# A change to a kernel

A Trainium2 kernel in raw Bass. Each change is traced through the code before it is run; then its result is given, and at the end why.

## The inputs

From the reference program:

~~~python
D_MODEL = 1024
BATCH = 1
SEQ = 256
DEPTH = 2
DEC_BATCH = 1
DEC_SEQ = 64
PAST_LEN = 128
CHUNK = 64
WINDOW = 128
HEAD_DIM = 64
SWA_HEADS = 8
SWA_KV_HEADS = 2
FOX_HEADS = 8
D_FF = 2816
CONV_W = 3
ROPE_THETA = 10000.0
Q_BLOCK = 128
LN_EPS = 1e-5
NEG = -1e30
ALPHA = (2.0 * DEPTH) ** 0.25
BETA = (8.0 * DEPTH) ** -0.25
SWA_Q = SWA_HEADS * HEAD_DIM
SWA_KV = SWA_KV_HEADS * HEAD_DIM
FOX_W = FOX_HEADS * HEAD_DIM
SIZES = [SWA_Q, SWA_KV, SWA_KV, FOX_W, FOX_W, FOX_W, FOX_HEADS, D_MODEL, D_MODEL]
SPLIT_AT = [int(v) for v in np.cumsum(SIZES)[:-1]]
D_IN = int(sum(SIZES))
V_COLS = [(SWA_Q + SWA_KV, SWA_Q + 2 * SWA_KV), (SWA_Q + 2 * SWA_KV + 2 * FOX_W, SWA_Q + 2 * SWA_KV + 3 * FOX_W)]
SCALE = HEAD_DIM ** -0.5
kernel_name = 'hybrid_swa_sink_fox_convffn_stream_step'
_drawn_inputs = setup_inputs
def setup_inputs(seed: int = 0) -> dict:
    key = jax.random.key(seed)
    ks = jax.random.split(key, 32)
    f32 = jnp.float32
    nrm = lambda k, shape, s: jax.random.normal(k, shape, f32) * s
    swa_rows = min(WINDOW, PAST_LEN)
    col_scale = jnp.ones((D_IN,), f32)
    for lo, hi in V_COLS:
        col_scale = col_scale.at[lo:hi].set(BETA)
    return {
        'x_prompt': nrm(ks[0], (BATCH, SEQ, D_MODEL), 1.0),
        'x_sample': nrm(ks[1], (DEC_BATCH, DEC_SEQ, D_MODEL), 1.0),
        'cache_swa_k': nrm(ks[2], (DEPTH, DEC_BATCH, swa_rows, SWA_KV_HEADS, HEAD_DIM), 1.0),
        'cache_swa_v': nrm(ks[3], (DEPTH, DEC_BATCH, swa_rows, SWA_KV_HEADS, HEAD_DIM), 1.0),
        'cache_fox_k': nrm(ks[4], (DEPTH, DEC_BATCH, PAST_LEN, FOX_HEADS, HEAD_DIM), 1.0),
        'cache_fox_v': nrm(ks[5], (DEPTH, DEC_BATCH, PAST_LEN, FOX_HEADS, HEAD_DIM), 1.0),
        'cache_fox_logf': jax.nn.log_sigmoid(1.0 + nrm(ks[6], (DEPTH, DEC_BATCH, PAST_LEN, FOX_HEADS), 1.0)),
        'state_conv': nrm(ks[7], (DEPTH, DEC_BATCH, CONV_W - 1, D_FF), 1.0),
        'w_in': nrm(ks[8], (DEPTH, D_MODEL, D_IN), D_MODEL ** -0.5) * col_scale,
        'b_f': 1.0 + nrm(ks[9], (DEPTH, FOX_HEADS), 0.1),
        'attn_sink': nrm(ks[10], (DEPTH, SWA_HEADS), 0.1),
        'w_pa': nrm(ks[11], (DEPTH, SWA_Q, D_MODEL), SWA_Q ** -0.5),
        'w_pb': nrm(ks[12], (DEPTH, FOX_W, D_MODEL), FOX_W ** -0.5),
        'w_o': nrm(ks[13], (DEPTH, D_MODEL, D_MODEL), D_MODEL ** -0.5) * BETA,
        'ln1_g': 1.0 + nrm(ks[14], (DEPTH, D_MODEL), 0.02),
        'ln1_b': nrm(ks[15], (DEPTH, D_MODEL), 0.02),
        'w_gate': nrm(ks[16], (DEPTH, D_MODEL, D_FF), D_MODEL ** -0.5),
        'w_up': nrm(ks[17], (DEPTH, D_MODEL, D_FF), D_MODEL ** -0.5) * BETA,
        'conv_w': nrm(ks[18], (DEPTH, CONV_W, D_FF), CONV_W ** -0.5),
        'conv_b': nrm(ks[19], (DEPTH, D_FF), 0.01),
        'w_down': nrm(ks[20], (DEPTH, D_FF, D_MODEL), D_FF ** -0.5) * BETA,
        'ln2_g': 1.0 + nrm(ks[21], (DEPTH, D_MODEL), 0.02),
        'ln2_b': nrm(ks[22], (DEPTH, D_MODEL), 0.02),
    }
def setup_inputs(seed=0):
    import zlib
    import numpy as np
    out = dict(_drawn_inputs(seed))
    spreads = {}
    factors = {'cache_fox_k': 4.098,
     'cache_fox_v': 2.743,
     'cache_fox_logf': 8.0,
     'state_conv': 3.173,
     'attn_sink': 64.0,
     'conv_b': 35.562}
    for name, (base, spread) in spreads.items():
        noise = np.random.default_rng([zlib.crc32(name.encode()), seed]).standard_normal(out[name].shape)
        drawn = base * np.exp(spread * noise) if base else spread * noise
        out[name] = __import__('jax').numpy.asarray(drawn.astype(out[name].dtype))
    for name, factor in factors.items():
        out[name] = (out[name] * factor).astype(out[name].dtype)
    return out
~~~

## The kernel

This version passes the check below. Parts that the changes do not touch are left out, as marked.

~~~python
from contextlib import ExitStack
import numpy as np
import concourse.bass as bass
from concourse import mybir
P = 128
F32, F32R, BF16 = mybir.dt.float32, mybir.dt.float32r, mybir.dt.bfloat16
ALU = mybir.AluOpType
ACT = mybir.ActivationFunctionType
AX = mybir.AxisListType
DM, TP, TS, DEPTH, PAST = 1024, 256, 64, 2, 128
HD, DFF, CONV = 64, 2816, 3
CHUNK = 64
# ... lines 13 to 15 left out
PART = (256 + 64) // 4
NEG = -1e30
THETA = 10000.0
TOK = TP + TS
KC = DM // P
FT = DFF // P
KEYS = TOK + PAST
KV = 10
NH = 8
PAIRS = 8
# ... lines 26 to 34 left out
SLOTS = 4
# ... lines 36 to 55 left out
AT = {u[:2] + ((u[2],) if u[0] == "down" else ()): n for n, u in enumerate(UNITS) if u}
GROUP = 3
# ... lines 58 to 63 left out
for _u in UNITS:
    if _u is None:
        continue
    if _u[0] == "pab":
        TILES += [("pa", _u[1]), ("pb", _u[1])]
# ... lines 69 to 75 stand in the diff
    kind, i = tile
    return AT[("pab", i)] if kind in ("pa", "pb") else AT[("down", i, 2)] if kind == "down" else AT[tile]
# ... lines 78 to 84 stand in the diff
at_unit(6, "logf", 0)
# ... lines 86 to 97 stand in the diff
    at_unit(_a, "soften", _p)
    at_unit(_a + 2, "turn", _p)
    at_unit(_a + 3, "values", _p)
for _k in range(2):
    at_unit(10 + 3 * _k, "sums", _k)
at_unit(AT[("pab", 2)], "root", 0)
at_unit(AT[("down", 0, 2)], "root", 1)
at_unit(AT[("wo", 1)], "shift", 0)
at_unit(AT[("down", 1, 2)], "shift", 1)
NORM_UNITS = [AT[("wo", KC - 1)], AT[("down", KC - 1, 2)]]
# ... lines 108 to 114 stand in the diff
for _u in range(TOP, NU):
    for _s, _i in SCHEDULE.get(_u, []):
# ... lines 117 to 126 stand in the diff
    USES.append(None)
# ... lines 128 to 136 stand in the diff
    f[:, CF_MEAN:CF_MEAN + P] = 1.0 / DM
    half = HD // 2
    inv = (1.0 / (np.float32(THETA) ** (np.arange(half, dtype=np.float32) / np.float32(half)))).astype(np.float32)
    pos = np.concatenate([np.arange(TP), PAST + np.arange(TS)]).astype(np.float32)
# ... lines 141 to 147 left out
    back = 2 * CHUNK
# ... lines 149 to 155 left out
def build(nc, A, O):
    (y_prompt, y_sample, p_swa_k, p_swa_v, p_fox_k, p_fox_v, p_logf, p_conv,
     s_swa_k, s_swa_v, s_fox_k, s_fox_v, s_logf, s_conv) = O
    with ExitStack() as ctx:
        def sb(name, shape, dt=F32):
            return ctx.enter_context(nc.sbuf_tensor(name, shape, dt))
        def sem(name):
            return ctx.enter_context(nc.semaphore(name))
# ... lines 164 to 178 left out
        kT = within("kT", 3 * PAIRS * TOK, [P, 5, KEYS])
        kv = within("kv", 3 * PAIRS * TOK + 5 * KEYS, [P, 3, KV * P])
# ... lines 181 to 195 left out
        logf = sb("logf", [NH, TOK])
# ... lines 197 to 201 left out
        logf_t = sb("logf_t", [P, 3, NH])
        stage = sb("stage", [P, 2, TP + P])
# ... lines 204 to 210 left out
        rden = sb("rden", [P, PAIRS, 5])
        EXT = TOK + 4
# ... lines 213 to 218 stand in the diff
        swapped = probs[:, 1, :].rearrange("p (k t) -> p k t", t=TOK)
        vectors = probs[:].rearrange("p a b -> p (a b)").rearrange("p (k t) -> p k t", t=TOK)
        shift, sum_q, sum_sq, mean_q, mean_sq, spread = [vectors[:, k, :] for k in range(6)]
        part_sq, part_rstd = mean_sq[:, 0:PART], roped_b[:, 0:PART]
        part_spread = spread[:, 0:PART]
# ... lines 224 to 230 left out
        g_halves = conv[:].rearrange("p a b -> p (a b)")[:, 0:DM // 2]
        b_halves = a_ext[:].rearrange("p a b -> p (a b)")[:, 0:DM // 2]
        mean_c, spread_c, rstd_c, offset_c = [sb(f"column{k}", [P, 3]) for k in range(4)]
        mean_p, msq_p, var_p = mean_q[0:96, 0:P], mean_sq[0:96, 0:P], spread[0:96, 0:P]
        bank = [ctx.enter_context(nc.psum_tensor(f"bank{i}", [P, 512], F32)) for i in range(8)]
        id32 = cf[:, CF_ID:CF_ID + P]
        mean_w = cf[:, CF_MEAN:CF_MEAN + P]
# ... lines 238 to 243 stand in the diff
        tables_in, forget_in = sem("tables_in"), sem("forget_in")
        matrices_in = sem("matrices_in")
# ... lines 246 to 252 left out
        copied = sem("copied")
        a_gated, b_gated = sem("a_gated"), sem("b_gated")
        spare_done = sem("spare_done")
        logf_turned = sem("logf_turned")
        x_hi_made, x_split = sem("x_hi_made"), sem("x_split")
        z_begun = sem("z_begun")
        z_ready, log_ready, logf_ready, f_ready = sem("z_ready"), sem("log_ready"), sem("logf_ready"), sem("f_ready")
        roped = sem("roped")
        kv_turned, keys_turned = sem("kv_turned"), sem("keys_turned")
# ... lines 262 to 274 left out
        history_set, conv_begun, conv_done = sem("history_set"), sem("conv_begun"), sem("conv_done")
        gelu_done, h_ready, h_hi_made, h_split = sem("gelu_done"), sem("h_ready"), sem("h_hi_made"), sem("h_split")
        tail_copied, tails_turned = sem("tail_copied"), sem("tails_turned")
# ... lines 278 to 282 left out
        rows_free = sem("rows_free")
        kv_stored, logf_stored, conv_stored, stored = (sem("kv_stored"), sem("logf_stored"), sem("conv_stored"),
# ... lines 285 to 288 left out
        def n(l, k, per):
            return l * per + k
        def unit_n(l, u):
# ... lines 292 to 305 stand in the diff
                    "o": (o_split, n(l, i + 1, PAIRS) + 1), "shift": (shift_ready, n(l, i + 1, 2)),
                    "mean": (mean_copied, n(l, i + 1, 2)), "part": (mean_squared, n(l, i + 1, 2)),
                    "square": (var_ready, n(l, i + 1, 2))}[kind]
        def tile_released(l, tile):
            kind, i = tile
# ... lines 311 to 316 stand in the diff
        landed_at = []
        for u in range(NU):
# ... lines 319 to 322 left out
        COLUMNS = slice(P, P + 3)
        Y_PARTS = [(0, 0), (1, 0), (2, 0), (2, 1), (0, 1), (1, 1)]
        Y_BANKS = [bank[6], bank[7], bank[0], bank[1], bank[2], bank[3]]
        Y_SAMPLE, Y_PROMPT = [2, 3], [0, 1, 4, 5]
        def y_half(k):
            half = Y_PARTS[k][1]
            return slice(half * DM // 2, (half + 1) * DM // 2)
        def y_place(k):
# ... lines 331 to 338 stand in the diff
            kind, _, c = UNITS[u]
            return (DOWN_CHUNKS[c][1] - DOWN_CHUNKS[c][0] if kind == "down" else KC) * P
        def small_inputs(queue, l):
            def load(dst, src):
                queue.dma_start(dst, src).then_inc(inputs_in[l], 16)
            load(logf_c[:], A["past_logf"][l])
            load(b_f[:], A["b_f"][l].rearrange("(h a) -> h a", a=1))
            load(sinks[:], A["attn_sink"][l].rearrange("(a h) -> a h", a=1).to_broadcast([P, NH]))
        def kept_inputs(queue, l):
            queue.dma_start(kT[:, :, TOK:KEYS], A["past_keys"][l].rearrange("p (t k) -> p t k", t=5))\
                .then_inc(kept_in[l], 16)
            queue.dma_start(par[:], A["params"][l]).then_inc(kept_in[l], 16)
# ... lines 351 to 354 left out
        GROUPS = [(0, 0, P), (0, P, TP), (1, 0, P), (1, P, TP), (2, 0, TS + PAST)]
        IN_ORDER = [4, 0, 1, 2, 3]
        @block.sync
        def _(sp):
# ... lines 359 to 364 left out
            def cached_values(l):
                for cols, name in ((slice(0, P), "cache_swa_v"), (slice(P, 5 * P), "cache_fox_v")):
                    sp.dma_start(vcache[:, cols], A[name][l, 0].rearrange("t h d -> t (h d)")).then_inc(vcache_in, 16)
# ... lines 368 to 393 left out
        def _(pool):
            def passed(wait_sem, value):
                pool.wait_ge(wait_sem, value)
                pool.sem_inc(gate_pass, 1)
# ... lines 398 to 404 left out
            nc.gpsimd.tensor_copy(cb[:], cb_wide).then_inc(masks_ready, 1)
            for l in range(DEPTH):
# ... lines 407 to 426 stand in the diff
                        pool.dma_start(out[:, 3 * P * hd:3 * P * (hd + 1)],
                                       f_rows[l, at + hd:at + hd + 1, 0:3 * P].to_broadcast([P, 3 * P])).then_inc(bias_in[p % 2], 16)
                        pool.dma_start(out[hd * TS:(hd + 1) * TS, 6 * P:],
                                       f_rows[l, at + hd:at + hd + 1, 3 * P:].to_broadcast([TS, TS + PAST])).then_inc(bias_in[p % 2], 16)
                def hide(p):
                    out = bias[:, p % 2, :]
                    pool.wait_ge(bias_in[p % 2], 64 * n(l, (p - 4) // 2 + 1, 2))
                    for hd in range(2):
                        part = out[:, 3 * P * hd:3 * P * (hd + 1)]
# ... lines 436 to 441 stand in the diff
                spread_forget(4)
# ... lines 443 to 458 stand in the diff
                               tails_t[2 * FT:4 * FT, :]).then_inc(conv_stored, 16)
                passed(logf_stored, 32 * n(l, 1, 1))
                passed(conv_stored, 32 * n(l, 1, 1))
                pool.sem_inc(rows_free, 1)
            last = DEPTH - 1
            passed(h_split, n(last, FT, FT))
            for src, row, halves in (("ln2_g", g_row, g_halves), ("ln2_b", b_row, b_halves)):
# ... lines 466 to 471 left out
            pool.wait_ge(kv_stored, 16 * STORES_KV * DEPTH)
            pool.wait_ge(logf_stored, 32 * DEPTH)
            pool.wait_ge(conv_stored, 32 * DEPTH)
            pool.wait_ge(stored, 32 * DEPTH)
        @block.tensor
        def _(pe):
            def claim(l, key):
                at = USE[key]
                back = at - 4
                while back >= 0 and USES[back] is None:
                    back -= 4
                if back >= 0:
                    pe.wait_ge(*released(l, USES[back]))
                elif l > 0:
                    last = len(USES) - 4 + at
                    while USES[last] is None:
                        last -= 4
                    pe.wait_ge(*released(l - 1, USES[last]))
                return bank[4 + at % 4]
            def claim_tile(l, tile):
                at = TILE[tile]
# ... lines 493 to 495 left out
            def products(out, slot, n_chunks, hi, lo, k0, begin, end, ready=None, c0=0):
                for c in range(n_chunks):
# ... lines 498 to 502 left out
                    mm = pe.matmul(out, wl, hi[:, k0 + c, :], start=False, stop=end and c == n_chunks - 1)
                return mm
            def group(l, u0, count):
# ... lines 506 to 510 left out
                for c in range(KC):
# ... lines 512 to 521 left out
                    for k, out in enumerate(outs):
                        mm = pe.matmul(out, w_hi[:, (u0 + k) % SLOTS, c, :], act_lo[:, c, :], start=False,
# ... lines 524 to 526 left out
            def unit(l, u):
# ... lines 528 to 536 left out
                if kind == "pab":
                    for part, k0 in (("pa", 0), ("pb", 4)):
                        out = claim_tile(l, (part, i))
                        mm = products(out[:, 0:TOK], slot, 4, o_hi, o_lo, k0, True, True, ready, c0=k0)
                elif kind == "down":
                    k0, k1 = DOWN_CHUNKS[c]
                    out = claim_tile(l, ("down", i)) if c == 0 else bank[TILE[("down", i)] % 4]
                    mm = products(out[:, 0:TOK], slot, k1 - k0, h_hi, h_lo, k0, c == 0, c == 2, ready)
                else:
                    out = claim_tile(l, (kind, i))
                    mm = products(out[:, 0:TOK], slot, KC, act_hi, act_lo, 0, True, True, ready)
                mm.then_inc(unit_used, credit(u))
            def done(mm):
                mm.then_inc(spare_done, 1)
            def turned(out, src):
                rows, cols = src.shape
                if cols == P:
                    return pe.transpose(out, src, id32[0:rows, 0:rows])
                return pe.matmul(out, src, id32[0:rows, 0:rows], start=True, stop=True)
            def settled():
                pe.sem_inc(gate_pass, 1)
            def step(l, kind, i):
                if kind == "params":
                    if l > 0:
                        spread_rstd(l - 1, 1)
                elif kind == "forget":
                    pe.wait_ge(forget_in, 16)
                    b = claim(l, ("forget", 0))
                    settled()
                    for c in range(KC):
                        g = c % 4
# ... lines 568 to 597 stand in the diff
                    pe.wait_ge(probs_ready, n(l, i + 1, PAIRS))
                    pr = probs[:, i % 2, :]
                    for hd in range(2):
                        b = claim(l, (f"t{hd}", i))
                        for k in range(3):
                            c0 = 3 * P * hd + k * P
                            mm = turned(b[:, k * P:(k + 1) * P], pr[:, c0:c0 + P])
# ... lines 605 to 616 left out
                elif kind == "norm":
# ... lines 618 to 623 left out
                    def by_part(out, src, start):
                        for g in range(4):
                            mm = pe.matmul(out[32 * g:32 * (g + 1), 0:PART], mean_w[:, 0:32],
# ... lines 627 to 640 left out
            def last_norm():
                l, i = DEPTH - 1, 1
                def part_sums(out, src, first):
                    for t in range(3):
                        c0 = t * P if t < 2 else TOK - P
                        mm = pe.matmul(out[32 * t:32 * (t + 1), 0:P], mean_w[:, 0:32], src[:, c0:c0 + P], start=first,
# ... lines 647 to 653 left out
                def turn_part(k, chunks=range(KC // 2)):
                    t, half = Y_PARTS[k]
                    c0 = t * P if t < 2 else TP - half * TS
                    for c in chunks:
                        at = (half * KC // 2 + c) * TOK + c0
                        mm = turned(Y_BANKS[k][:, c * P:(c + 1) * P], flat[:, at:at + P])
# ... lines 660 to 684 left out
            def spread_rstd(l, i):
                pe.wait_ge(rstd_ready, n(l, i + 1, 2))
                out = rstd_bank(i)
                for g in range(4):
                    mm = pe.matmul(out[:, g * PART:(g + 1) * PART], id32[:, 32 * g:32 * g + 1].to_broadcast([P, P]),
                                   part_rstd, start=True, stop=True)
                mm.then_inc(rstd_spread, 1)
            def scores(l, p):
                fox = p >= 4
                pe.wait_ge(kept_in[l], 16 * LANDED_KEPT)
                if fox:
                    pe.wait_ge(copied, n(l, COPIED[("qb", p - 4)], N_COPIED))
                else:
                    pe.wait_ge(roped, n(l, p + 2, 5))
# ... lines 699 to 701 left out
                for hd in range(2):
                    mm = pe.matmul(b[hd * HD:(hd + 1) * HD, 0:TS + PAST], q_alone[:, p % 4, hd, :], k[:, TP:KEYS],
# ... lines 704 to 709 left out
                for hd, b in enumerate(outs):
                    rows = slice(hd * HD, (hd + 1) * HD)
                    pe.matmul(b[:, 0:P], qT[rows, p, 0:P], k[rows, 0:P], start=True, stop=False)
                for hd, b in enumerate(outs):
                    rows = slice(hd * HD, (hd + 1) * HD)
                    mm = pe.matmul(b[:, P:3 * P], qT[rows, p, P:TP], k[rows, 0:TP], start=False, stop=True)
                    done(mm)
# ... lines 717 to 723 stand in the diff
                settled()
                f = 6 + p - 4 if fox else 1
                sample = P
                steps = [(lambda v, vc: kv[:, 0, v], lambda hd: probs_t[:, hd, 0:2 * P], 0, TP, True, False),
                         (lambda v, vc: kv[:, 1, v], lambda hd: probs_t[:, hd, 2 * P:3 * P], P, TP, False, True),
                         (lambda v, vc: vcache[:, vc], lambda hd: probs_t[:, 2, hd * TS:(hd + 1) * TS], TP, TOK, False,
# ... lines 730 to 732 left out
                for values_of, probs_of, c0, c1, start, stop in steps:
                    for hd in range(2):
                        v = slice(f * P + hd * HD, f * P + (hd + 1) * HD)
                        rows = slice(hd * HD, (hd + 1) * HD)
                        vc = slice((p - 3) * P + hd * HD, (p - 3) * P + (hd + 1) * HD) if fox else rows
                        mm = pe.matmul(b[rows, c0:c1], values_of(v, vc), probs_of(hd), start=start, stop=stop,
# ... lines 739 to 759 left out
        def _(act):
            sc = nc.scalar
            chain = [0]
            def link(ins):
                chain[0] += 1
                ins.then_inc(act_chain, 1)
# ... lines 766 to 774 left out
            def tile_wait(l, tile):
                act.wait_ge(unit_used, SLOTS + unit_n(l, last_unit(tile) + 1))
                return bank[TILE[tile] % 4]
            def after(l, u):
                kind, i, c = UNITS[u]
                if kind in ("qa", "qb"):
                    b = tile_wait(l, (kind, i))
                    if kind == "qa":
                        swap(l, i + 1, b, SCALE)
                    if kind == "qb":
                        for hd in range(2):
                            rows = slice(hd * HD, (hd + 1) * HD)
                            sc.activation(q_alone[rows, i, hd, :], b[rows, TP:TOK], ACT.Copy, scale=SCALE)
                    sc.activation(qT[:, i + (4 if kind == "qb" else 0), :], b[:, 0:TOK], ACT.Copy,
                                  scale=SCALE).then_inc(copied, 1)
# ... lines 790 to 811 stand in the diff
                    sc.copy(e[:, 2:2 + TP], b[:, 0:TP])
                    sc.copy(e[:, 4 + TP:4 + TOK], b[:, TP:TOK]).then_inc(copied, 1)
                    act.wait_ge(copied, n(l, COPIED[("gate", i)], N_COPIED))
                    act.wait_ge(history_set, n(l, i + 1, FT))
                    sc.activation(conv[:, i % 2, :], e[:, 2:4 + TOK], ACT.Identity,
# ... lines 817 to 820 left out
                elif kind == "up":
                    act.wait_ge(conv_done, n(l, i + 1, FT))
                    sc.activation(conv[:, i % 2, :], conv[:, i % 2, :], ACT.Gelu_apprx_tanh).then_inc(gelu_done, 1)
# ... lines 824 to 827 left out
            def swap(l, i, b, scale):
                if i >= 3:
                    act.wait_ge(roped, n(l, i - 2, 5))
                for p0 in range(0, P, HD // 2):
                    other = p0 + HD // 2 if p0 % HD == 0 else p0 - HD // 2
                    sc.activation(swapped[p0:p0 + HD // 2, i % 3, :], b[other:other + HD // 2, 0:TOK], ACT.Copy,
                                  scale=scale)
            def merged_hi(l, i):
                act.wait_ge(m_ready, n(l, i + 1, KC))
                sc.activation(act_hi[:, i, :], merged_a[:, i % 2, :], ACT.Copy, scale=0.5).then_inc(m_hi_made, 1)
            def square(l, norm, o):
                for k in range(FROM_SHIFTED) if o == FROM_SHIFTED - 1 else (o,) if o >= FROM_SHIFTED else ():
# ... lines 840 to 843 left out
                    sc.activation(gates[:, KC + k, :], gates[:, k, :], ACT.Square).then_inc(squared, 1)
            def h_part(l, j):
                act.wait_ge(h_ready, n(l, j + 1, FT))
# ... lines 847 to 857 stand in the diff
                    act.wait_ge(spare_done, v)
                    act.wait_ge(inputs_in[l], 16 * LANDED_INPUTS)
                    sc.activation(fz[:], b[0:NH, 0:TOK], ACT.Identity, bias=b_f[:])
                    sc.copy(fe[:], b[32:32 + NH, 0:TOK]).then_inc(z_begun, 1)
                elif kind == "logf":
                    act.wait_ge(z_ready, n(l, 1, 1))
                    link(sc.activation(fe[:], fz[:], ACT.Abs))
                    link(sc.activation(fe[:], fe[:], ACT.Exp, scale=-1.0))
                    sc.activation(fe[:], fe[:], ACT.Ln, bias=1.0).then_inc(log_ready, 1)
                elif kind == "scores":
                    pr = probs[:, i % 2, :]
                    for n_done, g in enumerate(IN_ORDER):
                        key, c0, w = GROUPS[g]
                        act.wait_ge(masked, n(l, 5 * i + n_done + 1, 5 * PAIRS))
                        part = pr[:, 3 * P * key + c0:3 * P * key + c0 + w]
                        ins = sc.activation(part, part, ACT.Exp, bias=nmax[:, i, g:g + 1], scale=-1.0,
                                            accum_out=den[:, i, g:g + 1])
                        if g in (1, 3, 4):
                            ins.then_inc(exp_done, 1)
                    if i < 4:
                        act.wait_ge(sink_ready, n(l, i + 1, 4))
                        sc.activation(sink_e[:, i, :], sink_e[:, i, :], ACT.Exp).then_inc(sink_done, 1)
                elif kind == "turn":
                    if i > 0:
                        act.wait_ge(spare_done, spare(l, ("o", i - 1))[1])
                    b, v = spare(l, ("t0", i))
                    act.wait_ge(spare_done, v)
                    sc.copy(probs_t[:, 0, :], b[:, 0:3 * P]).then_inc(turned_act, 1)
                    b, v = spare(l, ("t2", i))
                    act.wait_ge(spare_done, v)
                    sc.copy(probs_t[:, 2, 0:2 * P], b[:, 0:2 * P]).then_inc(turned_act, 1)
                elif kind == "values":
                    b, v = spare(l, ("o", i))
                    act.wait_ge(spare_done, v)
                    sc.copy(o_hi[:, i, :], b[:, 0:TOK]).then_inc(o_hi_made, 1)
                elif kind == "shift":
                    b, v = spare(l, ("shift", i))
                    act.wait_ge(spare_done, v)
                    sc.activation(shift, b[:, 0:TOK], ACT.Copy, scale=float(KC)).then_inc(shift_ready, 1)
# ... lines 897 to 900 left out
                elif kind == "norm":
# ... lines 902 to 904 left out
                    sc.activation(part_sq, part[:, 0:PART], ACT.Square).then_inc(mean_squared, 1)
                    act.wait_ge(var_ready, n(l, i + 1, 2))
                    sc.activation(part_spread, part_spread, ACT.Sqrt, bias=eps_t[:]).then_inc(spread_ready, 1)
                    b, v = spare(l, ("mean", i))
                    act.wait_ge(spare_done, v)
                    sc.copy(mean_q, b[:, 0:TOK]).then_inc(mean_copied, 1)
                    g0, b0 = (P_LN1G, P_LN1B) if i == 0 else (P_LN2G, P_LN2B)
                    def affine(out, o):
                        return sc.activation(out, gates[:, KC + o, :], ACT.Identity, bias=par[:, b0 + o:b0 + o + 1],
                                             scale=par[:, g0 + o:g0 + o + 1])
                    def split_tiles():
                        for o in range(KC):
                            act.wait_ge(scaled, n(l, KC * i + o + 1, 2 * KC))
                            if o > 0:
                                affine(xT[:, o, :], o)
# ... lines 920 to 929 stand in the diff
            def last_norm():
                act.wait_ge(mean_copied, n(DEPTH - 1, 2, 2))
                sc.activation(msq_p, mean_p, ACT.Square).then_inc(mean_squared, 1)
                act.wait_ge(spread_turned, 1)
                sc.activation(spread_c[:], SQUARE_BANK[:, COLUMNS], ACT.Sqrt, bias=eps_t[:]).then_inc(spread_ready, 1)
                act.wait_ge(y_begun, 1)
                for k in Y_SAMPLE:
                    rows = slice(TS * Y_PARTS[k][1], TS * (Y_PARTS[k][1] + 1))
                    act.wait_ge(y_turned, k + 1)
                    sc.activation(y_samples[rows, :], Y_BANKS[k][rows, :], ACT.Identity, bias=offset_c[rows, 2:3],
                                  scale=rstd_c[rows, 2:3]).then_inc(y_scaled, 1)
            def first_hi_parts(c):
                act.wait_ge(x_in[c], 16)
                sc.copy(act_hi[:, c, :], xT[:, c, :]).then_inc(x_hi_made, 1)
                act.wait_ge(first_in[c], 16)
                ins = sc.copy(w_hi[:, 0:GROUP, c, :], raw[:, 0:GROUP, c * P:(c + 1) * P])
                if c < KC - 1:
                    ins.then_inc(first_hi, 1)
                else:
                    ins.then_inc(hi_made, GROUP)
# ... lines 950 to 975 left out
            for half in range(2):
                act.dma_start(y_sample[0][:, half * DM // 2:(half + 1) * DM // 2],
                              y_samples[half * TS:(half + 1) * TS, :]).then_inc(y_stored, 16)
        @block.vector
        def _(dve):
            ve = nc.vector
            chain = [0]
            def link(ins):
                chain[0] += 1
                ins.then_inc(dve_chain, 1)
# ... lines 986 to 993 left out
            def tile_wait(l, tile):
                dve.wait_ge(unit_used, SLOTS + unit_n(l, last_unit(tile) + 1))
                return bank[TILE[tile] % 4]
            def after(l, u):
                kind, i, c = UNITS[u]
                if kind == "pab":
                    b = tile_wait(l, ("pa", i))
                    dve.wait_ge(copied, n(l, COPIED[("gb", i)], N_COPIED))
# ... lines 1002 to 1005 left out
                    b = tile_wait(l, ("pb", i))
                    gb = gates[:, KC + i, :]
                    ve.scalar_tensor_tensor(gb, gb, 1.0, b[:, 0:TOK], ALU.add, ALU.mult).then_inc(b_gated, 1)
                    dve.wait_ge(b_gated, n(l, i + 1, KC))
# ... lines 1010 to 1020 stand in the diff
                    dve.wait_ge(conv_begun, n(l, i + 1, FT))
                    for s, last in ((0, TP), (1, TOK + 2)):
                        ve.tensor_copy(tails[:].rearrange("p (s r j) -> p s r j", s=2, r=2)[:, s, :, i],
# ... lines 1024 to 1030 left out
                elif kind == "up":
                    b = tile_wait(l, ("up", i))
# ... lines 1033 to 1085 left out
            def step(l, kind, i):
# ... lines 1087 to 1093 left out
                elif kind == "forget":
                    b, _ = spare(l, ("forget", 0))
                    dve.wait_ge(z_begun, n(l, 1, 1))
                    link(ve.tensor_tensor(fz[:], fz[:], fe[:], ALU.add))
                    link(ve.tensor_tensor(fz[:], fz[:], b[64:64 + NH, 0:TOK], ALU.add))
# ... lines 1099 to 1104 stand in the diff
                    if l > 0:
                        dve.wait_ge(bias_ready, 4 * l)
                    cache0 = P + TOK
                    link(ve.tensor_tensor_scan(fsum[:, P:P + TP], ones8[:], logf[:, 0:TP], 0.0, ALU.mult, ALU.add))
                    link(ve.tensor_tensor_scan(fsum[:, cache0:NF], ones8[:, 0:PAST], logf_c[:], 0.0, ALU.mult,
                                               ALU.add))
                elif kind == "sums" and i == 1:
                    cache0 = P + TOK
# ... lines 1113 to 1124 stand in the diff
                    dve.wait_ge(copied, n(l, COPIED[("ka", 0) if i == 0 else ("qa", i - 1)], N_COPIED))
                    if i > 0:
                        dve.wait_ge(roped, n(l, i, 5))
# ... lines 1128 to 1130 left out
                    if i > 0:
                        for hd in range(2):
                            rows = slice(hd * HD, (hd + 1) * HD)
# ... lines 1134 to 1146 stand in the diff
                        dve.wait_ge(spare_done, spare(l, ("t2", i - 2))[1])
                    if i >= 4:
                        dve.wait_ge(bias_ready, n(l, i - 3, 4))
                    for g in IN_ORDER:
                        key, c0, w = GROUPS[g]
                        b, v = spare(l, (f"s{key}", i))
                        if g in (0, 2, 4):
                            dve.wait_ge(spare_done, v)
# ... lines 1155 to 1164 left out
                elif kind == "soften":
# ... lines 1166 to 1170 left out
                    for g, (key, c0, w) in enumerate(GROUPS):
                        pr = probs[:, i % 2, 3 * P * key + c0:3 * P * key + c0 + w]
                        ins = ve.tensor_scalar(pr, pr, rden[:, i, g:g + 1], None, ALU.mult)
                    ins.then_inc(probs_ready, 1)
                elif kind == "turn":
                    if i > 0:
                        dve.wait_ge(spare_done, spare(l, ("o", i - 1))[1])
# ... lines 1178 to 1347 left out
    keys = np.concatenate([np.asarray(inputs[k])[:, 0].reshape(DEPTH, PAST, -1) for k in ("cache_swa_k", "cache_fox_k")],
                          axis=2)
    rows = [np.asarray(inputs[k]).reshape(DEPTH, -1, P)
            for k in ("state_conv", "conv_w", "conv_b", "ln1_g", "ln1_b", "ln2_g", "ln2_b")]
# ... lines 1352 to 1379 left out
~~~

## The check

Each version is built for the chip and then run in the instruction-level simulator with its race detector on. The run must end, and the outputs must be finite and agree with the reference within bounds. A version can fail by a data race, a semaphore race, a deadlock, NaN or inf, wrong values, a read of memory that it has not written, or a refusal by the build. The simulator fills memory that was never written with NaN and refuses most reads of bytes that still belong to an earlier tile. The race detector takes semaphore waits and drains, with what follows from them, as order. Queue order serves between TensorE's matmuls and transposes, except in the row-tile case below; on another engine it does not order a compute instruction's write after an earlier compute instruction's read, whatever the distance. It also counts as data races, when nothing orders them, two engines on one PSUM bank and 32-partition quadrant, reads included; two matmuls from different row tiles of one tiling mode into one bank and quadrant; and two Pool instructions in which different Q7 cores both read or both write the same 16 partitions, the cores being counted from each operand's start partition. A wait on an engine's compute instruction covers its earlier compute instructions. Most reads of SBUF or PSUM bytes last written under another tensor's name are refused, padding included.

## Change 1, to the kernel above

~~~diff
--- before.py
+++ after.py
@@ -69,7 +69,7 @@
     elif _u[0] != "down" or _u[2] == 0:
         TILES.append(_u[:2])
 TILE = {t: n for n, t in enumerate(TILES)}
-BY_SCALAR = ("ka", "va", "qa", "kb", "vb", "qb", "ga", "gb", "gate")
+BY_SCALAR = ("ka", "qa", "kb", "qb", "ga", "gb", "gate")
 COPIED = {t: n + 1 for n, t in enumerate([t for t in TILES if t[0] in BY_SCALAR])}
 N_COPIED = len(COPIED)
 def last_unit(tile):
@@ -78,7 +78,6 @@
 SCHEDULE = {}
 def at_unit(u, *step):
     SCHEDULE.setdefault(u, []).append(step)
-KEY_TILES = [0, 2, 3, 4, 5]
 TOP = -1
 at_unit(TOP, "params", 0)
 at_unit(3, "forget", 0)
@@ -86,12 +85,10 @@
 at_unit(2, "rope", 0)
 at_unit(3, "rope", 1)
 at_unit(4, "rope", 2)
-at_unit(9, "logft", 0)
-at_unit(4, "kv", 1)
 at_unit(5, "rope", 3)
 at_unit(6, "rope", 4)
-for _t in range(4):
-    at_unit(14 + _t, "kv", 6 + _t)
+for _t in range(5):
+    at_unit(21 + 2 * _t, "keys", _t)
 for _p in range(PAIRS):
     _a = 8 + 3 * _p
     at_unit(_a, "scores", _p)
@@ -108,7 +105,7 @@
 SQUARES_AT = {AT[("wo", o)] + 1: (0, o) for o in range(KC - 1)}
 SQUARES_AT.update({AT[("down", o, 2)] + 1: (1, o) for o in range(KC - 1)})
 at_unit(NORM_UNITS[0], "norm", 0)
-at_unit(NORM_UNITS[0], "keys", 0)
+at_unit(NORM_UNITS[0], "spread", 0)
 at_unit(NORM_UNITS[1], "norm", 1)
 at_unit(AT[("down", 0, 1)], "tails", 0)
 USES = []
@@ -117,10 +114,7 @@
         if (_s, _i) == ("norm", 1):
             while len(USES) % 4 != 0:
                 USES.append(None)
-        if _s == "keys":
-            USES += [("kv", t) for t in KEY_TILES]
-            continue
-        USES += [(k, _i) for k in {"params": (), "logf": (), "rope": (), "sums": (), "root": (), "soften": (), "scores": ("s2", "s0", "s1"), "turn": ("t0", "t1", "t2"),
+        USES += [(k, _i) for k in {"params": (), "keys": (), "spread": (), "logf": (), "rope": (), "sums": (), "root": (), "soften": (), "scores": ("s2", "s0", "s1"), "turn": ("t0", "t1", "t2"),
                                    "values": ("o",), "norm": ("part", "square", "mean")}.get(_s, (_s,))]
 FROM_SHIFTED = 3
 while len(USES) % 4:
@@ -128,9 +122,9 @@
 USE = {u: n for n, u in enumerate(USES) if u}
 USED = {u: n + 1 for n, u in enumerate(u for u in USE if u[0] not in ("part", "square"))}
 N_USES = len(USED)
-KV_TILES = [("ka", 0), ("va", 0)] + [("kb", t) for t in range(4)] + [("vb", t) for t in range(4)]
+V_TILES, N_KEYS = [1, 6, 7, 8, 9], 5
 LANDED_INPUTS, LANDED_KEPT = 3, 2
-STORES_KV = 8
+STORES_KV = 4 + 8 * N_KEYS
 def constants():
     f = np.zeros((P, CF_ALL), np.float32)
     f[:, CF_ID:CF_ID + P] = np.eye(P)
@@ -213,6 +207,7 @@
         a_ext = sb("a_ext", [P, 2, EXT])
         conv = sb("conv", [P, 2, EXT - 2])
         hf = stage[:, :, 0:TOK]
+        blocks = [stage[:, 1, 0:TOK], conv[:, 0, 0:TOK], conv[:, 1, 0:TOK], a_ext[:, 0, 4:EXT], a_ext[:, 1, 4:EXT]]
         tails = sb("tails", [P, 4 * FT])
         tails_t = sb("tails_t", [4 * FT, P])
         merged_a = probs_t[:].rearrange("p a b -> p (a b)")[:, 0:2 * TOK].rearrange("p (a b) -> p a b", a=2)
@@ -238,6 +233,10 @@
         cos, sin = cf[:, CF_COS:CF_COS + TOK], cf[:, CF_SIN:CF_SIN + TOK]
         cb_wide = kv[:].rearrange("p a b -> p (a b)")[:, 0:CB_ALL]
         f_rows = nc.dram_tensor("f_rows", (DEPTH, NH, NF), F32, kind="Internal").ap()
+        v_rows = nc.dram_tensor("v_rows", (DEPTH, len(V_TILES), TOK, P), F32, kind="Internal").ap()
+        v_turned, v_zeroed = sem("v_turned"), sem("v_zeroed")
+        v_away = [sem(f"v_away{k}") for k in range(len(V_TILES))]
+        v_back = [sem(f"v_back{k}") for k in range(len(V_TILES))]
         f_stored = sem("f_stored")
         bias_in, bias_ready = [sem("bias_in0"), sem("bias_in1")], sem("bias_ready")
         masks_in, masks_ready = sem("masks_in"), sem("masks_ready")
@@ -292,14 +291,10 @@
             return l * NU + u
         def rstd_bank(i):
             return bank[(TILE[("gate", 1)] + 1) % 4 if i == 0 else 3]
-        def values_count(i):
-            return 1 if i == 1 else i - 4
         def released(l, key):
             kind, i = key
             return {"forget": (z_ready, n(l, 1, 1)),
-                    "logft": (logf_turned, n(l, 1, 1)),
-                    "kv": (keys_turned, n(l, KEY_TILES.index(i) + 1, 5)) if i in KEY_TILES
-                    else (kv_turned, n(l, values_count(i), 5)), "tails": (tails_turned, n(l, 1, 1)),
+                    "tails": (tails_turned, n(l, 1, 1)),
                     "s2": (masked, n(l, 5 * i + 1, 5 * PAIRS)), "s0": (masked, n(l, 5 * i + 3, 5 * PAIRS)),
                     "s1": (masked, n(l, 5 * i + 5, 5 * PAIRS)), "t0": (turned_act, n(l, 2 * i + 1, 2 * PAIRS)),
                     "t1": (turned_dve, n(l, i + 1, PAIRS)), "t2": (turned_act, n(l, 2 * i + 2, 2 * PAIRS)),
@@ -311,6 +306,7 @@
             if kind in BY_SCALAR:
                 return copied, n(l, COPIED[tile], N_COPIED)
             return {"pa": (a_gated, n(l, i + 1, KC)), "pb": (b_gated, n(l, i + 1, KC)),
+                    "va": (v_turned, n(l, 1, 5)), "vb": (v_turned, n(l, i + 2, 5)),
                     "wo": (r_ready, n(l, i + 1, 2 * KC)), "down": (r_ready, n(l, KC + i + 1, 2 * KC)),
                     "up": (h_ready, n(l, i + 1, FT))}[kind]
         per_slot = [0] * SLOTS
@@ -331,8 +327,6 @@
             return y_rows[:, Y_PARTS[k][0], y_half(k)]
         y_samples = y_rows[:, 2, 0:DM // 2]
         block = ctx.enter_context(nc.Block())
-        def value_stage(i):
-            return 1 if i == 1 else i % 2
         def spare(l, key):
             return bank[4 + USE[key] % 4], n(l, USED[key], N_USES)
         def width(u):
@@ -407,20 +401,32 @@
                 keep = PAST - TS
                 pool.dma_start(s_swa_k[l, 0, 0:keep], A["cache_swa_k"][l, 0, TS:PAST]).then_inc(stored, 16)
                 pool.dma_start(s_swa_v[l, 0, 0:keep], A["cache_swa_v"][l, 0, TS:PAST]).then_inc(stored, 16)
-                passed(logf_turned, n(l, 1, 1))
-                pool.dma_start(p_logf[l, 0].rearrange("(t p) h -> p t h", p=P), logf_t[:, 0:2, :]).then_inc(logf_stored, 16)
-                pool.dma_start(s_logf[l, 0], logf_t[0:TS, 2, :]).then_inc(logf_stored, 16)
-                def store_kv(dst_p, dst_s, f0, nf, window_only):
-                    cols = slice(f0 * P, (f0 + nf) * P)
-                    if window_only:
-                        pool.dma_start(dst_p[l, 0].rearrange("t h d -> t (h d)"), kv[:, 1, cols]).then_inc(kv_stored, 16)
-                        pool.dma_start(dst_s[l, 0, keep:PAST].rearrange("t h d -> t (h d)"),
-                                       kv[0:TS, 2, cols]).then_inc(kv_stored, 16)
-                    else:
-                        pool.dma_start(dst_p[l, 0].rearrange("(t p) h d -> p t (h d)", p=P),
-                                       kv[:, 0:2, cols]).then_inc(kv_stored, 16)
-                        pool.dma_start(dst_s[l, 0].rearrange("t h d -> t (h d)"),
-                                       kv[0:TS, 2, cols]).then_inc(kv_stored, 16)
+                def by_block(rows):
+                    return rows.rearrange("(b i) j -> i b j", i=32)
+                def blocks_away(k):
+                    passed(v_turned, n(l, k + 1, len(V_TILES)))
+                    for a in range(4):
+                        pool.dma_start(by_block(v_rows[l, k, :, 32 * a:32 * (a + 1)]),
+                                       blocks[k][32 * a:32 * (a + 1), :].rearrange("i (b j) -> i b j", j=32))\
+                            .then_inc(v_away[k], 16)
+                def values_back(k):
+                    cols = slice(V_TILES[k] * P, (V_TILES[k] + 1) * P)
+                    passed(v_away[k], 64 * n(l, 1, 1))
+                    pool.dma_start(kv[:, 0:2, cols], v_rows[l, k, 0:TP].rearrange("(t p) d -> p t d", p=P))\
+                        .then_inc(v_back[k], 16)
+                    pool.dma_start(kv[0:TS, 2, cols], v_rows[l, k, TP:TOK]).then_inc(v_back[k], 16)
+                def keys_away(t):
+                    passed(keys_turned, n(l, t + 1, N_KEYS))
+                    cols = slice(0, P) if t == 0 else slice((t - 1) * P, t * P)
+                    prompt, sample = ((p_swa_k[l, 0], s_swa_k[l, 0, keep:PAST]) if t == 0
+                                      else (p_fox_k[l, 0], s_fox_k[l, 0]))
+                    from_token = TP - P if t == 0 else 0
+                    for a in range(4):
+                        at = slice(cols.start + 32 * a, cols.start + 32 * (a + 1))
+                        src = blocks[t][32 * a:32 * (a + 1), :]
+                        for out, c0, c1 in ((prompt, from_token, TP), (sample, TP, TOK)):
+                            pool.dma_start(by_block(out.rearrange("t h d -> t (h d)")[:, at]),
+                                           src[:, c0:c1].rearrange("i (b j) -> i b j", j=32)).then_inc(kv_stored, 16)
                 def spread_forget(p):
                     out, at = bias[:, p % 2, :], 2 * (p - 4)
                     for hd in range(2):
@@ -436,6 +442,15 @@
                         nc.gpsimd.tensor_tensor(part, cb[:, CB_FOX:CB_FOX + 3 * P], part, ALU.subtract)
                     part = out[:, 6 * P:]
                     nc.gpsimd.tensor_tensor(part, cb[:, CB_SMP:CB_ALL], part, ALU.subtract).then_inc(bias_ready, 1)
+                blocks_away(0)
+                passed(z_ready, n(l, 1, 1))
+                passed(masks_ready, 1)
+                for f in V_TILES:
+                    ins = nc.gpsimd.memset(kv[TS:P, 2, f * P:(f + 1) * P], 0.0)
+                ins.then_inc(v_zeroed, 1)
+                values_back(0)
+                for k in range(1, len(V_TILES)):
+                    blocks_away(k)
                 passed(f_ready, n(l, 1, 1))
                 pool.dma_start(f_rows[l], fsum[:]).then_inc(f_stored, 16)
                 passed(f_stored, 16 * n(l, 1, 1))
@@ -443,16 +458,27 @@
                 spread_forget(5)
                 hide(4)
                 hide(5)
+                for k in range(1, len(V_TILES)):
+                    values_back(k)
                 for p in (6, 7):
                     passed(masked, n(l, 5 * (p - 2) + 5, 5 * PAIRS))
                     spread_forget(p)
                     hide(p)
-                passed(kv_turned, n(l, 5, 5))
-                store_kv(p_swa_v, s_swa_v, 1, 1, True)
-                store_kv(p_fox_v, s_fox_v, 6, 4, False)
-                passed(keys_turned, n(l, 5, 5))
-                store_kv(p_swa_k, s_swa_k, 0, 1, True)
-                store_kv(p_fox_k, s_fox_k, 2, 4, False)
+                passed(logf_ready, n(l, 1, 1))
+                pool.dma_start(p_logf[l, 0].rearrange("t h -> h t"), logf[:, 0:TP],
+                               allow_slow_non_contiguous=True).then_inc(logf_stored, 16)
+                pool.dma_start(s_logf[l, 0].rearrange("t h -> h t"), logf[:, TP:TOK],
+                               allow_slow_non_contiguous=True).then_inc(logf_stored, 16)
+                for t in range(N_KEYS):
+                    keys_away(t)
+                for k in range(len(V_TILES)):
+                    passed(v_back[k], 32 * n(l, 1, 1))
+                swa, fox = slice(P, 2 * P), slice(6 * P, KV * P)
+                pool.dma_start(p_swa_v[l, 0].rearrange("t h d -> t (h d)"), kv[:, 1, swa]).then_inc(kv_stored, 16)
+                pool.dma_start(s_swa_v[l, 0, keep:PAST].rearrange("t h d -> t (h d)"),
+                               kv[0:TS, 2, swa]).then_inc(kv_stored, 16)
+                pool.dma_start(p_fox_v[l, 0].rearrange("(t p) h d -> p t (h d)", p=P), kv[:, 0:2, fox]).then_inc(kv_stored, 16)
+                pool.dma_start(s_fox_v[l, 0].rearrange("t h d -> t (h d)"), kv[0:TS, 2, fox]).then_inc(kv_stored, 16)
                 passed(tails_turned, n(l, 1, 1))
                 pool.dma_start(p_conv[l, 0].rearrange("r (j p) -> (r j) p", p=P), tails_t[0:2 * FT, :]).then_inc(conv_stored, 16)
                 pool.dma_start(s_conv[l, 0].rearrange("r (j p) -> (r j) p", p=P),
@@ -568,30 +594,8 @@
                         mm = pe.matmul(b[32 * g:32 * g + NH, 0:TOK], w_f[:, l, c, :], xT[:, c, :], start=c < 4,
                                        stop=c >= 4)
                     done(mm)
-                elif kind == "logft":
-                    pe.wait_ge(logf_ready, n(l, 1, 1))
-                    b = claim(l, ("logft", 0))
-                    settled()
-                    for t in range(3):
-                        w = P if t < 2 else TS
-                        mm = turned(b[0:w, t * NH:(t + 1) * NH], logf[:, t * P:t * P + w])
-                    done(mm)
-                elif kind == "keys":
-                    for k, t in enumerate(KEY_TILES):
-                        if k == 2:
-                            spread_rstd(l, 0)
-                        step(l, "kv", t)
-                elif kind == "kv":
-                    b = claim(l, ("kv", i))
-                    if i == 0:
-                        pe.wait_ge(roped, n(l, 1, 5))
-                        src = kT[:, 0, :]
-                    else:
-                        pe.wait_ge(copied, n(l, COPIED[KV_TILES[i]], N_COPIED))
-                        src = kT[:, i - 1, :] if 2 <= i < 6 else stage[:, value_stage(i), :]
-                    for t in range(3):
-                        mm = turned(b[:, t * P:(t + 1) * P], src[:, t * P:(t + 1) * P])
-                    done(mm)
+                elif kind == "spread":
+                    spread_rstd(l, 0)
                 elif kind == "scores":
                     scores(l, i)
                 elif kind == "turn":
@@ -717,7 +721,8 @@
             def values(l, p):
                 fox = p >= 4
                 pe.wait_ge(vcache_in, 32 * n(l, 1, 1))
-                pe.wait_ge(kv_turned, n(l, values_count(6 + p - 4) if fox else 1, 5))
+                pe.wait_ge(v_zeroed, n(l, 1, 1))
+                pe.wait_ge(v_back[p - 3 if fox else 0], 32 * n(l, 1, 1))
                 pe.wait_ge(turned_act, n(l, 2 * p + 2, 2 * PAIRS))
                 pe.wait_ge(turned_dve, n(l, p + 1, PAIRS))
                 b = claim(l, ("o", p))
@@ -790,22 +795,18 @@
                 elif kind == "kb":
                     b = tile_wait(l, (kind, i))
                     sc.copy(kT[:, 1 + i, 0:TOK], b[:, 0:TOK]).then_inc(copied, 1)
-                elif kind in ("ka", "va", "vb"):
+                elif kind == "ka":
                     b = tile_wait(l, (kind, i))
-                    k = 0 if kind == "ka" else value_stage(1 if kind == "va" else 6 + i)
-                    if kind == "vb":
-                        back = ("kv", 6 + i - 2) if i >= 2 else ("kv", 1)
-                        act.wait_ge(spare_done, spare(l, back)[1])
-                        act.wait_ge(roped, n(l, 1, 5))
-                    if kind == "ka":
-                        swap(l, 0, b, 1.0)
-                    sc.copy(stage[:, k, 0:TOK], b[:, 0:TOK]).then_inc(copied, 1)
+                    swap(l, 0, b, 1.0)
+                    sc.copy(stage[:, 0, 0:TOK], b[:, 0:TOK]).then_inc(copied, 1)
                 elif kind in ("ga", "gb"):
                     b = tile_wait(l, (kind, i))
                     sc.activation(gates[:, i + (KC if kind == "gb" else 0), :], b[:, 0:TOK], ACT.Tanh,
                                   scale=0.5).then_inc(copied, 1)
                 elif kind == "gate":
                     b = tile_wait(l, ("gate", i))
+                    if i == 0:
+                        act.wait_ge(kv_stored, 16 * n(l, STORES_KV, STORES_KV))
                     e = a_ext[:, i % 2, :]
                     if i >= 2:
                         act.wait_ge(conv_done, n(l, i - 1, FT))
@@ -847,11 +848,6 @@
                 if j == 8:
                     act.wait_ge(kv_stored, 16 * n(l, STORES_KV, STORES_KV))
                 sc.copy(h_hi[:, j, :], hf[:, j % 2, :]).then_inc(h_hi_made, 1)
-            def keys_out(l, t):
-                b, v = spare(l, ("kv", t))
-                act.wait_ge(spare_done, v)
-                sc.copy(kv[:, 0:2, t * P:(t + 1) * P], b[:, 0:2 * P].rearrange("p (t c) -> p t c", t=2))
-                sc.copy(kv[0:TS, 2, t * P:(t + 1) * P], b[0:TS, 2 * P:3 * P]).then_inc(keys_turned, 1)
             def step(l, kind, i):
                 if kind == "forget":
                     b, v = spare(l, ("forget", 0))
@@ -920,10 +916,7 @@
                             affine(act_hi[:, o, :], o).then_inc(x_hi_made, 1)
                     if i == 0:
                         hi_part(l, NORM_UNITS[0] + 4)
-                        keys_out(l, KEY_TILES[0])
                         split_tiles()
-                        for t in KEY_TILES[1:]:
-                            keys_out(l, t)
                     else:
                         hi_part(l + 1, 3)
                         split_tiles()
@@ -1010,11 +1003,18 @@
                     ve.tensor_tensor(ma, ma, gb, ALU.add).then_inc(m_ready, 1)
                     if i > 0:
                         merged_lo(l, i - 1)
+                elif kind in ("va", "vb"):
+                    k = 0 if kind == "va" else i + 1
+                    b = tile_wait(l, (kind, i))
+                    if k > 0 and l > 0:
+                        dve.wait_ge(kv_stored, 16 * n(l - 1, STORES_KV, STORES_KV))
+                    ve.transpose(blocks[k], b[:, 0:TOK]).then_inc(v_turned, 1)
                 elif kind == "wo" or (kind == "down" and c == 2):
                     norm_tile(l, kind, 0 if kind == "wo" else 1, i)
                 elif kind == "gate":
                     e, cv = a_ext[:, i % 2, :], conv[:, i % 2, :]
                     if i == 0:
+                        dve.wait_ge(kv_stored, 16 * n(l, STORES_KV, STORES_KV))
                         history(l, 0)
                     if i + 1 < FT:
                         history(l, i + 1)
@@ -1099,6 +1099,7 @@
                     ve.tensor_tensor(fz[:], fz[:], b[96:96 + NH, 0:TOK], ALU.add).then_inc(z_ready, 1)
                 elif kind == "logf":
                     dve.wait_ge(log_ready, n(l, 1, 1))
+                    dve.wait_ge(rows_free, n(l, 1, 1))
                     ve.scalar_tensor_tensor(logf[:], fz[:], 0.0, fe[:], ALU.min, ALU.subtract).then_inc(logf_ready, 1)
                 elif kind == "sums" and i == 0:
                     dve.wait_ge(logf_ready, n(l, 1, 1))
@@ -1113,12 +1114,6 @@
                     link(ve.tensor_tensor_scan(fsum[:, P + TP:cache0], ones8[:, 0:TS], logf[:, TP:TOK],
                                                fsum[:, NF - 1:NF], ALU.mult, ALU.add))
                     ve.tensor_copy(fsum[:, 0:P], fsum[:, P:2 * P]).then_inc(f_ready, 1)
-                elif kind == "logft":
-                    b, v = spare(l, ("logft", 0))
-                    dve.wait_ge(spare_done, v)
-                    dve.wait_ge(rows_free, n(l, 1, 1))
-                    ve.tensor_copy(logf_t[:, 0:2, :], b[:, 0:2 * NH].rearrange("p (t h) -> p t h", t=2))
-                    ve.tensor_copy(logf_t[0:TS, 2, :], b[0:TS, 2 * NH:3 * NH]).then_inc(logf_turned, 1)
                 elif kind == "rope":
                     x = stage[:, 0, 0:TOK] if i == 0 else qT[:, i - 1, :]
                     out = kT[:, 0, 0:TOK] if i == 0 else qT[:, i - 1, :]
@@ -1134,13 +1129,9 @@
                             ve.tensor_tensor(q_alone[rows, i - 1, hd, :], roped_a[rows, TP:TOK], roped_b[rows, TP:TOK],
                                              ALU.add)
                     ve.tensor_tensor(out, roped_a[:], roped_b[:], ALU.add).then_inc(roped, 1)
-                elif kind == "kv":
-                    b, v = spare(l, ("kv", i))
-                    dve.wait_ge(spare_done, v)
-                    if i == 1:
-                        dve.wait_ge(masks_ready, 1)
-                    ve.tensor_copy(kv[:, 0:3, i * P:(i + 1) * P],
-                                   b[:, 0:3 * P].rearrange("p (t c) -> p t c", t=3)).then_inc(kv_turned, 1)
+                elif kind == "keys":
+                    dve.wait_ge(v_away[i], 64 * n(l, 1, 1))
+                    ve.transpose(blocks[i], kT[:, i, 0:TOK]).then_inc(keys_turned, 1)
                 elif kind == "scores":
                     dve.wait_ge(masks_ready, 1)
                     if i >= 2:
~~~

### Trace

1. The diff in order.
   - `BY_SCALAR` drops va and vb, so `COPIED` and `N_COPIED` shrink.
   - `KEY_TILES` and the logft/kv steps go. Steps `keys` 0..4 come at units 21, 23, 25, 27, 29, and `spread` joins norm 0.
   - `USES` loses logft and kv. `STORES_KV` becomes 4 + 8*5 = 44.
   - `blocks` names five views of stage, conv and a_ext. `v_rows` is DRAM. `v_turned`, `v_zeroed`, `v_away[5]` and `v_back[5]` are new.
   - `released` and `tile_released` follow.
   - Pool gains block stores, value reloads, a memset of kv and direct logf stores.
   - PE loses the kv transposes; `values` waits on `v_zeroed` and `v_back`.
   - ACT loses the va/vb copies and `keys_out`; its gate 0 waits `kv_stored`.
   - DVE transposes va/vb and the keys, and waits `rows_free` in logf.

2. Layout. `ve.transpose(blocks[k], b[:, 0:TOK])` works in 32x32 blocks (the Trainium skill's Vector page), and 128 and 320 both divide by 32. Block partition 32a+i, column 32b+j holds feature 32a+j of token 32b+i. `by_block` with `(b i) j -> i b j` puts that at row 32b+i, column 32a+j. For a=3, b=9, i=31, j=31 this is token 319, feature 127. Both sides of that DMA are [32, 10, 32], dim 0 alone steps partitions, and the last dim is contiguous. The layout is right.

3. Views. conv is 322 wide and a_ext slot columns 4:324 give 320; every view is [128, 320] fp32. The key pieces: t=0 stores columns 128:256 (4 blocks) into 128 rows and 256:320 (2 blocks) into rows 64:128. For t=4 the columns are 384:512, matching kb 3. Shapes agree.

4. Counts. Each `blocks_away` adds 4*16 = 64, each `values_back` 2*16 = 32. Waits are 64(l+1) and 32(l+1). Keys make 5*4*2 = 40 stores and values 4, so 44 per layer; gate waits 704 in layer 0 and 1408 in layer 1. `v_turned` runs 1 for va, i+2 for vb, and 5l is added. Pair 4 uses `v_back[1]`, which is tile 6, the `f` that `values` reads. All sums meet.

5. Does DVE write blocks while Pool's DMA still reads? Key step i waits `v_away[i]` at 64(l+1) before overwriting. In layer 1, vb waits 704 on `kv_stored`. va has no such wait, but DVE passed gate 0 of layer 0 with `kv_stored` at 704, so the key DMA on stage slot 1 has ended. hf's later reads precede the down products, and va's `tile_wait` follows them through `unit_used`. Closed.

6. Do the gate-phase users of conv and a_ext collide? ACT waits 704 before its first copy into e, and DVE waits it before `history(l, 0)`. Slot 1 comes later on both. Layer 0's conv and a_ext reads feed `h_ready` and the down products, which precede layer 1's vb through `unit_used`. Closed on the printed lines; the h code is left out.

7. Does DVE see finished keys? kT slot 0 is written by rope 0, and rope 1 waits `roped` at 5l+1, long before unit 21. Slots 1..4 are ACT copies with no direct DVE wait. Key step 1 at 23 follows DVE scores 4 at unit 20, whose `spare_done` follows PE's wait on qb 0's copy. Key step 4 stands before scores 7 in unit 29. DVE already waited scores 6 at unit 26. PE by then has claimed tiles of the units before it, each claim waiting for the tile four back. The old kv steps placed at 4 and 14..17 suggest the projections end near unit 17, so kb 3's copy lies before that. The exact UNITS order is left out; the printed placement supports cover, without proving it.

8. kv contents. It first holds `cb_wide`. Pool waits `z_ready` and `masks_ready` before `memset(kv[TS:P, 2, ...])`. Layer 1's z_ready comes after PE's forget products, behind all down products, so h data there is finished with. The last memset raises `v_zeroed`, covering its predecessors. The reload fills slots 0, 1 and rows 0:64 of slot 2, disjoint from the memset's rows 64:128. PE waits both. Key columns are no longer filled, and no printed consumer reads them: the stores take columns 128:256 and 768:1280. Closed.

9. DRAM order: `values_back(k)` first passes `v_away[k]` at the full 64, the completion that the skill's DMA page demands before a dependent DMA. Each tile has its own pair of semaphores, so partial completions cannot mix between tiles. Closed.

10. Can Pool stall the ring? It waits `v_turned` 5, then `f_ready` (sums 1 at unit 13), hides 4 and 5, then issues the reloads for k=1..4. DVE's vb work precedes unit 20, where scores 4 wants `bias_ready`. Pairs 6 and 7 wait `masked` of pairs 4 and 5; values 4 at unit 23 needs only its own reload. Key steps need `v_away`, issued before f_ready is passed. Gate 0 needs keys_turned 5 and v_back, neither depending on gates. No cycle appears.

11. `rows_free` at l=0 is waited at 1 now at unit 6 instead of 9. The old layer could reach its end increment only after `logf_turned`, itself behind this wait, so an increment before the loop must be in the omitted lines. In layer 1 it needs 2, given after layer 0's `logf_stored`, so the new DMA reads of logf are finished before the overwrite. Closed.

12. Spare banks: USES begins forget, s2, s0, s1, t0, t1, t2, o, with period 7 per pair. t0 claims forget's bank after z_ready; s2 of pair 1 takes t0's after `turned_act`; t0 of pair 1 takes o's after `o_split`. Each neighbour four back has a released entry. norm 1 is still aligned to 4, keeping the fixed Y banks. `spread` claims no spare and follows norm on PE, as rstd needs. Closed.

13. Operands: the DVE transpose reads a PSUM tile with one input and writes SBUF; Pool touches only SBUF and DRAM. The strided logf store is 8 by 256 single elements, 2048 short runs, well under the descriptor figure given for HWDGE; the skill gives no count for this Pool case, only the carveout. Its `allow_slow_non_contiguous` flag acknowledges the pattern.

14. Forecast: no printed line breaks. The riskiest new access is DVE's read of kT slot 4 in key step 4, closed by DVE's scores 6 wait on `spare_done` and PE's cumulative tile claims; the remaining doubt is the hidden unit order and builder acceptance of the transposes. A pass is expected.

Verdict before the run: it passes the check (chance of passing: 75 in 100).

### Result

The version passed the check.

## Why change 1 passed

A near version failed with a data race:

~~~text
RaceCondition: Single-core race (core 0)
WRITE(a_ext) without proper synchronization with prior op READ(a_ext) that updates kv_stored to 400, but this WRITE only waited on kv_stored >= 0. The prior op is SDMA packets on SWDGE queue 0 (qPoolDynamic) engines 0,1,2,3,4,5,6,7,8,9,10,11,12,13,14,15 (#83 on engine 0).
Prior Instruction I-948 :  PL DMACopy out=[dt.float32@out_4_set+256:[[512, 32], [16384, 8], [1, 32]]] in=[dt.float32@a_ext_set+4:[[648, 32], [32, 8], [1, 32]]] queue=qPoolDynamic mode=Copy oob_is_err=True cce_op=AluOpType.bypass single_packet=False ant_dge_precooked=False  update:S[kv_stored]+=16
[cut]
~~~

From that version to this one:

~~~diff
--- before.py
+++ after.py
@@ -806,4 +806,6 @@
                 elif kind == "gate":
                     b = tile_wait(l, ("gate", i))
+                    if i == 0:
+                        act.wait_ge(kv_stored, 16 * n(l, STORES_KV, STORES_KV))
                     e = a_ext[:, i % 2, :]
                     if i >= 2:
@@ -1013,4 +1015,5 @@
                     e, cv = a_ext[:, i % 2, :], conv[:, i % 2, :]
                     if i == 0:
+                        dve.wait_ge(kv_stored, 16 * n(l, STORES_KV, STORES_KV))
                         history(l, 0)
                     if i + 1 < FT:
~~~

The case is decided by the code's new aliasing and by the message. `blocks` puts staged keys in `conv` and `a_ext`, and Pool's DMAs read them there late in the layer. The gate tiles then write the same bytes. `tile_wait` says nothing about those reads.

Both writers are held by `kv_stored, 16 * n(l, STORES_KV, STORES_KV)`: ACT before `sc.copy(e[:, 2:2 + TP], ...)`, DVE before `history(l, 0)`. That is 16*44 = 704 in layer 0. It counts 40 key stores and 4 value stores, so every staged block has been read.

The near version lacked both waits. Its message shows a write to `a_ext` that had waited on `kv_stored` >= 0, against a read bringing it to 400. 400/16 = 25: the first store of t=3, after 3*8 = 24. Its source, `a_ext_set+4`, fits `a_ext[:, 0, 4:EXT]`, and its destination offset 256 fits block a=0 of that tile. The writing instruction is cut off, so it is likely ACT's first gate copy or DVE's `history(l, 0)`. The Trainium skill's DMA page gives the full completion count as the author's ordering. A version with only one of the two waits was not run.

On a chip. No chip run of this version is shown, and a pass in the simulator leaves that open.

The trace in hindsight. Step 6 decided it: both writers wait for 704, with step 4's recount of 44 stores. Step 10 is false in "needs only its own reload": `values` also waits on `vcache_in`, `v_zeroed`, `turned_act` and `turned_dve`. Its list for gate 0, "needs keys_turned 5 and v_back", omits that Pool's queue first passes `masked` of pair 5 and `logf_ready`; neither depends on gates, so no cycle follows. Step 13 says that the DVE transpose reads a PSUM tile; that holds for va and vb only, since the `keys` steps transpose `kT[:, i, 0:TOK]`, which lies in SBUF. Step 7's "suggest the projections end near unit 17" is a guess about left-out unit order. Step 11 infers an unseen first `rows_free` increment, and step 6 leaned on unprinted h code. The result settles, for the simulator, the doubts over the `kT` slot 4 read, `rows_free` and builder acceptance of the transposes.

To carry over. When a change stages data for late DMA reads in buffers that a later phase reuses, check that every engine which writes them first in that phase waits for the full store count, itself or through a signal raised after such a wait (as `rows_free` is here), and recount that total from the DMA loops.
